# A change to a kernel

A Trainium2 kernel in Tile for eight cores. Each change is traced through the code before it is run; then its result is given, and at the end why.

## The inputs

From the reference program:

~~~python
D_MODEL = 1024
BATCH = 1
SEQ = 256
DEPTH = 1
HEAD_DIM = 64
NSA_HEADS = 8
NSA_KV_GROUPS = 2
NSA_REP = NSA_HEADS // NSA_KV_GROUPS
CMP_BLOCK = 32
CMP_STRIDE = 16
CMP_HIDDEN = 128
SLC_BLOCK = 64
SLC_TOP = 16
NSA_WINDOW = 512
NSA_QBLOCK = 64
FORCE_SCORE = 1.0e4
DIL_CONFIGS = ((128, 1), (512, 4), (2048, 16))
DIL_GROUPS = 3
DIL_HEADS_PER_GROUP = 4
DIL_HEADS = DIL_GROUPS * DIL_HEADS_PER_GROUP
DIL_QBLOCK = 128
D_FF = 2816
CONV_WIDTH = 3
RMS_EPS = 1e-6
NEG_INF = -1e30
D_IN = (NSA_HEADS * HEAD_DIM + 6 * NSA_KV_GROUPS * HEAD_DIM + 3 * NSA_HEADS
        + 3 * DIL_HEADS * HEAD_DIM + 2 * D_MODEL)
kernel_name = "hybrid_nsa_dilated_gated_merge"
_drawn_inputs = setup_float32
def setup_float32(seed: int = 0) -> dict:
    key = jax.random.key(0)
    ks = jax.random.split(key, 20)
    f = jnp.float32
    dh = HEAD_DIM
    def nrm(k, shape, scale):
        return jax.random.normal(k, shape, f) * scale
    return {
        "x": jax.random.normal(ks[0], (BATCH, SEQ, D_MODEL), f),
        "g_mix": 1.0 + nrm(ks[1], (DEPTH, D_MODEL), 0.01),
        "w_in": nrm(ks[2], (DEPTH, D_MODEL, D_IN), D_MODEL ** -0.5),
        "pe_cmp_k": nrm(ks[3], (DEPTH, CMP_BLOCK, dh), 0.1),
        "w_cmp_k1": nrm(ks[4], (DEPTH, CMP_BLOCK * dh, CMP_HIDDEN), (CMP_BLOCK * dh) ** -0.5),
        "w_cmp_k2": nrm(ks[5], (DEPTH, CMP_HIDDEN, dh), CMP_HIDDEN ** -0.5),
        "pe_cmp_v": nrm(ks[6], (DEPTH, CMP_BLOCK, dh), 0.1),
        "w_cmp_v1": nrm(ks[7], (DEPTH, CMP_BLOCK * dh, CMP_HIDDEN), (CMP_BLOCK * dh) ** -0.5),
        "w_cmp_v2": nrm(ks[8], (DEPTH, CMP_HIDDEN, dh), CMP_HIDDEN ** -0.5),
        "w_proj_nsa": nrm(ks[9], (DEPTH, NSA_HEADS * dh, D_MODEL), (NSA_HEADS * dh) ** -0.5),
        "w_proj_dil": nrm(ks[10], (DEPTH, DIL_HEADS_PER_GROUP * dh, D_MODEL), (DIL_HEADS_PER_GROUP * dh) ** -0.5),
        "w_out": nrm(ks[11], (DEPTH, D_MODEL, D_MODEL), D_MODEL ** -0.5),
        "g_ffn": 1.0 + nrm(ks[12], (DEPTH, D_MODEL), 0.01),
        "w_up": nrm(ks[13], (DEPTH, D_MODEL, 2 * D_FF), D_MODEL ** -0.5),
        "conv_w": nrm(ks[14], (DEPTH, CONV_WIDTH, D_FF), CONV_WIDTH ** -0.5),
        "conv_b": nrm(ks[15], (DEPTH, D_FF), 0.01),
        "w_down": nrm(ks[16], (DEPTH, D_FF, D_MODEL), D_FF ** -0.5),
        "g_final": 1.0 + nrm(ks[17], (D_MODEL,), 0.01),
    }
def setup_float32(seed=0):
    import zlib
    import numpy as np
    out = dict(_drawn_inputs(seed))
    spreads = {}
    factors = {'g_mix': 8.0,
     'pe_cmp_k': 8.0,
     'pe_cmp_v': 9.743,
     'g_ffn': 30.866,
     'conv_b': 41.613,
     'g_final': 33.064}
    for name, (base, spread) in spreads.items():
        noise = np.random.default_rng([zlib.crc32(name.encode()), seed]).standard_normal(out[name].shape)
        drawn = base * np.exp(spread * noise) if base else spread * noise
        out[name] = __import__('jax').numpy.asarray(drawn.astype(out[name].dtype))
    for name, factor in factors.items():
        out[name] = (out[name] * factor).astype(out[name].dtype)
    return out
def setup_inputs():
    return {k: jnp.asarray(v).astype(jnp.bfloat16) for k, v in setup_float32(0).items()}
~~~

## The kernel

This version passes the check below. Parts that the changes do not touch are left out, as marked.

~~~python
import ml_dtypes
import numpy as np
import concourse.bass as bass
from concourse import mybir
BF = mybir.dt.bfloat16
FH = mybir.dt.float16
F32 = mybir.dt.float32
ACTF = mybir.ActivationFunctionType
ALU = mybir.AluOpType
AX = mybir.AxisListType
GROUPS = [list(range(8))]
BIG = 1.0e30
EPS = 1e-6
DIL = ((128, 1), (512, 4), (2048, 16))
DBASE = 1304
def input_shard_spec():
    ax = ("core_a", "core_b", "hbm")
    return {
        "w_cmp_k1": (None, ax[1:], None),
        "w_cmp_v1": (None, ax[1:], None),
        "pe_cmp_k": (None, ax[1:], None),
        "pe_cmp_v": (None, ax[1:], None),
# ... lines 23 to 48 left out
    tab = np.zeros((8, 128, 20), np.float32)
# ... lines 50 to 62 left out
def kernel(tc, ins, outs):
    nc = tc.nc
    V, A, T, G, S = nc.vector, nc.scalar, nc.tensor, nc.gpsimd, nc.sync
# ... lines 66 to 72 left out
    pid = S.partition_id()
# ... lines 74 to 81 left out
    gg_v = pid_v // 4
    coff_v = (pid_v % 4) * 8
    with tc.sbuf_pool(name="sb", bufs=1) as sb, tc.psum_pool(name="ps", bufs=1) as psp:
        def st(name, shape, dt=BF):
            return sb.tile(shape, dt, name=name)
        def ps(shape, dt=F32, tag="ps", bufs=5):
            return psp.tile(shape, dt, name=tag, tag=tag, bufs=bufs)
        def ld(name, shape, src, dt=BF, eng=S):
            t = st(name, shape, dt)
            eng.dma_start(out=t[:], in_=src)
            return t
# ... lines 93 to 95 left out
        S.dma_start(out=x_sb[:, 0, :], in_=xin[:, 0, :])
        A.dma_start(out=x_sb[:, 1, :], in_=xin[:, 1, :])
# ... lines 98 to 101 left out
        idh = ld("idh", [128, 128], idh_d[:, :], FH, A)
        gmix_b = ld("gmix_b", [128, 8], ins["g_mix"][0].rearrange("(p k) -> p k", p=128), BF, A)
        wcb = st("wcb", [128, 8, 2, 64])
        S.dma_start(out=wcb[:, :, 0, :], in_=win[:, :, bass.ds(512 + gg * 64, 64)])
        S.dma_start(out=wcb[:, :, 1, :], in_=win[:, :, bass.ds(640 + gg * 64, 64)])
        tab = ld("tab", [128, 20], tab_d[bass.ds(pid, 1), :, :].rearrange("o p c -> (o p) c"), F32)
# ... lines 108 to 116 left out
        wk = ld("wk", [128, 8, 64], win[:, :, bass.ds(768 + ss * 256 + gg * 64, 64)])
# ... lines 118 to 122 left out
        S.dma_start(out=md[:], in_=md_d[bass.ds(ss, 1), :, :, :].rearrange("o p g k -> (o p) g k"))
        w2 = {n: ld("w2" + n, [128, 64], ins[f"w_cmp_{n}2"][0]) for n in "kv"}
        mcmp = ld("mcmp", [128, 2, 32], mcmp_d[:, :, :])
        def after(dma, what):
            tc.add_manual_dep(dma.ins, what.ins.name, mybir.DependencyInfo(mybir.DependencyClass.Sync, mybir.DependencyReason.DATA),
                              reason="late load")
        wvg = st("wvg", [128, 8, 134])
        wm = st("wm", [128, 8, 2, 128])
        cwr = st("cwr", [4, 352])
        wup = st("wup", [128, 8, 2, 352])
        wupi = ins["w_up"][0].rearrange("(k p) c -> p k c", p=128)
        def load_wup(h, j):
            return S.dma_start(out=wup[:, 2 * h:2 * h + 2, j, :], in_=wupi[:, 2 * h:2 * h + 2, bass.ds(2816 * j + pid * 352, 352)])
        wo = st("wo", [128, 8, 128])
        wo_src = ins["w_out"][0].rearrange("(p k) c -> p k c", p=128)
        def loads_mid(what):
            late = []
            def lda(t, src):
                late.append(S.dma_start(out=t, in_=src))
            lda(wvg[:, :, 128:134], win[:, :, bass.ds(1280 + pp * 6, 6)])
            lda(wvg[:, :, 0:64], win[:, :, bass.ds(896 + ss * 256 + gg * 64, 64)])
            lda(wvg[:, :, 64:128], win[:, :, bass.ds(DBASE + 2048 + pp * 64, 64)])
            for j in (1, 0):
                for h in range(2):
                    lda(wm[:, 4 * h:4 * h + 4, j, :], win[:, 4 * h:4 * h + 4, bass.ds(3608 + 1024 * j + pid * 128, 128)])
            wdl = st("wdl", [64, 4, 128])
            wna = st("wna", [128, 4, 128])
            gffn_b = st("gffn_b", [128, 1])
            lda(gffn_b[:], ins["g_ffn"][0].rearrange("(p o) -> p o", o=1))
            lda(cwr[0:3, :], ins["conv_w"][0])
            lda(cwr[3:4, :], ins["conv_b"][:, :])
            lda(wdl[:], ins["w_proj_dil"][0].rearrange("(k p) c -> p k c", p=64))
            lda(wna[:], ins["w_proj_nsa"][0].rearrange("(k p) c -> p k c", p=128))
            for h in range(2):
                lda(wo[:, 4 * h:4 * h + 4, :], wo_src[:, 4 * h:4 * h + 4, :])
            late.append(load_wup(0, 0))
            late.append(load_wup(1, 0))
            for d in late:
                after(d, what)
            return wdl, wna, gffn_b
        GC = st("GC", [128, 8, 30], F32)
        GD = st("GD", [64, 8, 256], FH)
# ... lines 165 to 168 left out
        GS = st("GS", [128, 8, 2], F32)
        G4 = [st(f"G4_{i}", [128, 8, 256]) for i in range(2)] + [st(f"G4_{2 + t}", [128, 6, 128]) for t in range(2)]
        GF = [st(f"GF_{t}", [128, 8, 1], F32) for t in range(2)]
        G5 = [st(f"G5_{t}", [128, 8, 128]) for t in range(2)]
        every = [GC, GD, G1b, *G1, *G2, *G3, GS, *G4, *GF, *G5]
        with tc.collective(replica_groups=GROUPS, shared_outs=[e[:] for e in every], sems=len(every)) as cc:
            sems = iter(cc.sems)
            def gather(dst, payload):
                sem = next(sems)
                cc.remote_dma_broadcast_einops(dst[:], payload, remote_sem=sem, repeat="R p f -> S p R f")
                cc.wait_inc(sem, 16, acquire=[dst[:]])
            def gather_rows(dst, payload, k):
                sem = next(sems)
                cc.remote_dma_broadcast_einops(dst[:], payload, remote_sem=sem, repeat="R (a k) f -> S (R a) k f", sizes={"k": k})
                cc.wait_inc(sem, 16, acquire=[dst[:]])
            def a2a(dst, payload):
                sem = next(sems)
                cc.remote_dma_broadcast_einops(dst[:], payload, remote_sem=sem, rearrange="R P S F -> S P R F")
                cc.wait_inc(sem, 16, acquire=[dst[:]])
            def warm(n, src, w=256, tag="ps"):
                j = ps([128, 256], tag=tag, bufs=5 if tag == "ps" else 1)
                for _ in range(n):
                    T.matmul(j[:, 0:w], src[:, 0:128], src[:, 0:w], start=True, stop=True)
            E = mybir.EngineType
# ... lines 193 to 206 left out
            gmix = st("gmix", [128, 8], F32)
            Vp = st("Vp", [128, 2, 4, 192], FH)
            hdk = st("hdk", [128, 32])
            hdv = st("hdv", [128, 4, 32])
            ones = st("ones", [128, 128])
            onesh = st("onesh", [128, 128], FH)
            dg = st("dg", [128, 5, 128], FH)
            usb = st("usb", [128, 3, 258])
            z8 = st("z8", [128, 8], F32)
# ... lines 216 to 236 left out
                    pt = [ps([128, 5, 128], tag="sd", bufs=1), ps([128, 3, 128])]
                    dv = [(0, 5, pt[0])]
                else:
                    pt = [ps([128, 4, 128]), ps([128, 3, 128]), ps([128, 1, 128], tag="acc", bufs=1)]
# ... lines 241 to 255 left out
            G.memset(usb[:, :, 0:2], 0.0)
            def proj(out_ap, w_of_k):
                for t in range(2):
                    for k in range(8):
                        T.matmul(out_ap[:, t * 128:(t + 1) * 128], w_of_k(k), hT[t][:, k, :], start=(t == 0 and k == 0),
                                 stop=(t == 1 and k == 7), skip_group_check=True)
            def projh(out_ap, w_of_k, t):
                for k in range(8):
                    T.matmul(out_ap, w_of_k(k), hT[t][:, k, :], start=(k == 0), stop=(k == 7))
            X = st("X", [128, 8, 15], FH)
# ... lines 266 to 269 left out
            def hidden():
                for kv in range(2):
                    r = slice(64 * kv, 64 * kv + 64)
                    ph = ps([128, 15])
                    for l in range(8):
                        T.matmul(ph[:], w1[r, l, :], X[r, l, :], start=(l == 0), stop=(l == 7))
                    A.activation(payc[:, 15 * kv:15 * kv + 15], ph[:], ACTF.Copy)
                gather(GC, payc[:])
            def blk_mm(j):
                pb = [ps([128, 128]) for t in range(2)]
                for t in range(2):
                    projh(pb[t][:], lambda k: wblk[:, k, j * 128:(j + 1) * 128], t)
                return pb
            def blk_out(j, pb):
                last = None
                for hh in range(2):
                    r = slice(64 * hh, 64 * hh + 64)
                    s0, s1 = (pb[t][r, :].rearrange("p (o f) -> p o f", o=1).to_broadcast([64, 2, 128]) for t in range(2))
                    A.activation(payd[:, j, hh, :, 0:128], s0, ACTF.Copy, scale=tab[r, 12:13])
                    last = V.tensor_scalar(payd[:, j, hh, :, 128:256], s1, tab[r, 12:13], None, ALU.mult)
                return last
# ... lines 291 to 302 left out
            wdl, wna, gffn_b = loads_mid(gate)
            G.memset(Vp[:], 0.0)
            G.memset(ones[:], 1.0 / 1024)
            G.memset(onesh[:], 1.0)
            sps = [ps([128, 2, 128 * (t + 1)]) for t in range(2)]
            def bias(t):
                n = 128 * (t + 1)
                for i in range(2):
                    T.matmul(sps[t][:, i, :], dg[:, i, :], mc[:, 256 - n:256], start=(i == 0), stop=False, skip_group_check=True)
            pk = ps([64, 256])
            proj(pk[:], lambda k: wk[:, k, :])
            kT = st("kT", [64, 256], FH)
            A.activation(kT[:], pk[:], ACTF.Copy)
            z = st("z", [128, 2, 15], F32)
            V.tensor_reduce(z[:], GC[:, bass.ds(gg_v * 4, 4), :].rearrange("p r (a b) -> p a b r", a=2), AX.X, ALU.add)
            z2 = st("z2", [128, 2, 15], F32)
            V.tensor_tensor(z2[:], z[:], z[:], ALU.mult)
            V.tensor_scalar(z2[:], z2[:], 0.044715, 1.0, ALU.mult, ALU.add)
            V.tensor_tensor(z2[:], z2[:], z[:], ALU.mult)
            Q = [st(f"Q{t}", [64, 2, 128], FH) for t in range(2)]
            nm = [st(f"nm{t}", [128, 2], F32) for t in range(2)]
            P = [st(f"P{t}", [128, 2, 128 * (t + 1)], FH) for t in range(2)]
            l = [st(f"l{t}", [128, 2], F32) for t in range(2)]
            for t in range(2):
                pq = ps([128, 128])
                projh(pq[:], lambda k: wq[:, k, :], t)
                bias(t)
                for i in range(2):
                    A.activation(Q[t][:, i, :], pq[64 * i:64 * i + 64, :], ACTF.Copy, scale=0.125)
            A.activation(z2[:], z2[:], ACTF.Tanh, scale=0.7978845608028654)
            for t in range(2):
                n = 128 * (t + 1)
                for i in range(2):
                    T.matmul(sps[t][:, i, :], Q[t][:, i, :], kT[:, :n], start=False, stop=True, skip_group_check=True)
                V.tensor_reduce(nm[t][:], sps[t][:], AX.X, ALU.max, negate=True)
                if t == 0:
                    V.scalar_tensor_tensor(hdk[:, 0:15], z2[:, 0, :], 1.0, z[:, 0, :], ALU.add, ALU.mult)
            sd = ps([128, 3, 256], tag="sd", bufs=1)
            def dbias(g):
                T.matmul(sd[:, g, :], dg[:, 2 + g, :], md[:, g, :], start=(g != 1), stop=False, skip_group_check=True)
            for g in range(3):
                dbias(g)
            for g in range(3):
                T.matmul(sd[:, g, :], GD[:, g, bass.ds(ss_pe * 128, 128)], GD[:, 3 + g, :], start=False, stop=True, skip_group_check=True)
            pkc = ps([64, 32])
            T.matmul(pkc[:], w2["k"][:], hdk[:], start=True, stop=True)
            kcT = st("kcT", [64, 32], FH)
            for t in range(2):
                for i in range(2):
                    A.activation(P[t][:, i, :], sps[t][:, i, :], ACTF.Exp, bias=nm[t][:, i:i + 1], accum_out=l[t][:, i:i + 1])
                if t == 0:
                    A.activation(kcT[:], pkc[:], ACTF.Copy, scale=0.5)
            pg = ps([128, 2, 6])
            for t in range(2):
                for k in range(8):
                    T.matmul(pg[:, t, :], hT[t][:, k, :], wvg[:, k, 128:134], start=(k == 0), stop=(k == 7), skip_group_check=True)
            tg = st("tg", [128, 2, 6], F32)
            A.activation(tg[:], pg[:], ACTF.Tanh, scale=0.5)
            sc = ps([128, 4, 32])
            for j in range(4):
                T.matmul(sc[:, j, :], dg[:, j // 2, :], mcmp[:, j % 2, :], start=(j == 0), stop=False, skip_group_check=True)
            for j in range(4):
                T.matmul(sc[:, j, :], Q[j % 2][:, j // 2, :], kcT[:], start=False, stop=True, skip_group_check=True)
            pvt = ps([128, 2, 2, 64], FH)
            for b in range(2):
                for g in range(2):
                    T.transpose(pvt[:, b, g, :], GD[:, 6 + g, b * 128:(b + 1) * 128], idh[0:64, 0:64])
            vc_s = st("vc_s", [128, 64])
            gw = st("gw", [128, 2, 2], F32)
            gcm = st("gcm", [128, 2, 2], F32)
            G.tensor_scalar(gw[:], tg[:, :, bass.ds(1 + ss_g, 4)][:, :, 0:4:3], 1.0, 0.5, ALU.add, ALU.mult)
            G.tensor_scalar(gcm[:].rearrange("p i t -> p t i"), tg[:, :, 0:6:3], 1.0, None, ALU.add)
            G.tensor_tensor(gcm[:].rearrange("p i t -> p (i t)"), gcm[:].rearrange("p i t -> p (i t)"), tab[:, 8:12], ALU.mult)
            pvs = []
            for t in range(2):
                pv = ps([128, 128])
                pvs.append(pv)
                for k in range(8):
                    T.matmul(pv[:], hT[t][:, k, :], wvg[:, k, 0:128], start=(k == 0), stop=(k == 7))
            nmd = st("nmd", [128, 1], F32)
            r = [st(f"r{t}", [128, 2], F32) for t in range(2)]
            mcx = st("mcx", [128, 4], F32)
            sc_s = st("sc_s", [128, 4, 32], F32)
            sc_e = st("sc_e", [128, 4, 32], F32)
            V.tensor_reduce(nmd[:], sd[:], AX.XY, ALU.max, negate=True)
            Pd = st("Pd", [128, 3, 256], FH)
            ld_ = st("ld_", [128, 1], F32)
            A.activation(Pd[:], sd[:], ACTF.Exp, bias=nmd[:], accum_out=ld_[:])
            for t in range(2):
                V.reciprocal(r[t][:], l[t][:])
            V.tensor_reduce(mcx[:], sc[:], AX.X, ALU.max)
            V.tensor_tensor(sc_s[:], sc[:], mcx[:].rearrange("p (a o) -> p a o", o=1).to_broadcast([128, 4, 32]), ALU.subtract)
            A.activation(sc_e[:], sc_s[:], ACTF.Exp)
            A.activation(Vp[:, :, 1:3, 64:128], pvt[:], ACTF.Copy)
            for t in range(2):
                A.activation(Vp[:, t, 0:4:3, 64:128], pvs[t][:].rearrange("p (a b) -> p a b", a=2), ACTF.Copy)
            D = [st(f"D{t}", [128, 2, 128], FH) for t in range(2)]
            PT = [st(f"PT{t}", [128, 2, 128 * (t + 1)], FH) for t in range(2)]
            def nsa_d(t, eng):
                for i in range(2):
                    eng.tensor_scalar(D[t][:, i, :], idh[:], r[t][:, i:i + 1], gw[:, t, i:i + 1], ALU.mult, ALU.mult)
            nsa_d(1, G)
            nsa_d(0, V)
            V.reciprocal(ld_[:], ld_[:])
            Dd = st("Dd", [128, 128], FH)
            V.tensor_scalar(Dd[:], idh[:], ld_[:], None, ALU.mult)
            lc = st("lc", [128, 4], F32)
            V.tensor_reduce(lc[:], sc_e[:], AX.X, ALU.add)
            V.scalar_tensor_tensor(hdv[:, :, 0:15], z2[:, 1:2, :].to_broadcast([128, 4, 15]), 1.0,
                                   z[:, 1:2, :].to_broadcast([128, 4, 15]), ALU.add, ALU.mult)
            V.reciprocal(lc[:], lc[:])
            Pc = st("Pc", [128, 4, 32], FH)
            sg = st("sg", [128, 2, 256], F32)
            pzs = {}
            def merge_mm(j, ts=(0, 1), ks=range(8)):
                if j not in pzs:
                    pzs[j] = ps([128, 256])
                for t in ts:
                    for k in ks:
                        T.matmul(pzs[j][:, t * 128:(t + 1) * 128], wm[:, k, j, :], hT[t][:, k, :], start=(t == 0 and k == 0),
                                 stop=(t == 1 and k == 7), skip_group_check=True)
                return pzs[j]
            def merge_act(j, pz):
                A.activation(sg[:, j, :], pz[:], ACTF.Tanh, scale=0.5)
                G.tensor_scalar(sg[:, j, :], sg[:, j, :], 1.0, 0.5, ALU.add, ALU.mult)
            pps = {}
            def nsa_p(t):
                pps[t] = ps([128, 2, 128]) if t == 0 else ps([128, 4, 128], tag="sd", bufs=1)
                for i in range(2):
                    for b in range(t + 1):
                        T.matmul(pps[t][:, i * (t + 1) + b, :], P[t][:, i, b * 128:(b + 1) * 128], D[t][:, i, :],
                                 start=True, stop=True, skip_group_check=True)
            def nsa_pv(t):
                for i in range(2):
                    for b in range(t + 1):
                        T.matmul(O_ps[t][:], Vp[:, b, 0, 64 - 64 * i:192 - 64 * i],
                                 PT[t][:, i, b * 128:(b + 1) * 128], start=(i == 0 and b == 0), stop=False, skip_group_check=True)
            O_ps = [ps([128, 128], tag="acc", bufs=1)]
            nsa_p(0)
            merge_mm(1, (0,), range(4))
            ppd = [ps([128, 2, 256]), ps([128, 1, 256])]
            for g in range(3):
                for b in range(2):
                    T.matmul(ppd[g // 2][:, g % 2, b * 128:(b + 1) * 128], Pd[:, g, b * 128:(b + 1) * 128], Dd[:], start=True, stop=True,
                             skip_group_check=True)
            nsa_p(1)
            pvc = ps([128, 64])
            T.matmul(pvc[:], hdv[:].rearrange("p a b -> p (a b)"), w2["v"][:], start=True, stop=True)
            merge_mm(1, (0,), range(4, 8))
            A.activation(PT[0][:], pps[0][:], ACTF.Copy)
            PTd = [st(f"PTd{g}", [128, 2, 128], FH) for g in range(3)]
            V.tensor_copy(PTd[0][:].rearrange("p a b -> p (a b)"), ppd[0][:, 0, :])
            V.tensor_tensor(lc[:], lc[:], gcm[:].rearrange("p a b -> p (a b)"), ALU.mult)
            V.tensor_tensor(Pc[:], sc_e[:], lc[:].rearrange("p (a o) -> p a o", o=1).to_broadcast([128, 4, 32]), ALU.mult)
            V.tensor_copy(PTd[1][:].rearrange("p a b -> p (a b)"), ppd[0][:, 1, :])
            A.activation(vc_s[:], pvc[:], ACTF.Copy)
            VC = st("VC", [128, 2, 2, 64])
            G.tensor_tensor(VC[:], vc_s[:].rearrange("p (a b c) -> p a b c", a=1, b=1).to_broadcast([128, 2, 2, 64]),
                            tab[:, 13:17].rearrange("p (a b c) -> p a b c", a=2, b=2).to_broadcast([128, 2, 2, 64]), ALU.mult)
            A.activation(PTd[2][:].rearrange("p a b -> p (a b)"), ppd[1][:, 0, :], ACTF.Copy)
            A.activation(PT[1][:].rearrange("p i (b q) -> p (i b) q", b=2), pps[1][:], ACTF.Copy)
            nsa_pv(0)
            ptc = ps([128, 128], FH)
            T.transpose(ptc[:], Pc[:].rearrange("p a b -> p (a b)"), idh[:])
            PTc = st("PTc", [128, 128], FH)
            V.tensor_copy(PTc[:], ptc[:])
            Od = ps([64, 128])
            for n, g in enumerate((0, 2, 1)):
                for b in range(2):
                    T.matmul(Od[:], Vp[:, b, 1 + g, 64:128], PTd[g][:, b, :], start=(n == 0 and b == 0), stop=(n == 2 and b == 1))
            pay1b = st("pay1b", [64, 128])
            A.activation(pay1b[:], Od[:], ACTF.Copy)
            gather(G1b, pay1b[:])
            O_ps.append(ps([128, 128]))
            T.matmul(O_ps[0][:], VC[:, 0, :, :], PTc[:], start=False, stop=True, skip_group_check=True)
            nsa_pv(1)
            T.matmul(O_ps[1][:], VC[:, 1, :, :], PTc[:], start=False, stop=True, skip_group_check=True)
            pay1 = [st(f"pay1_{t}", [128, 128]) for t in range(2)]
            V.tensor_copy(pay1[0][:], O_ps[0][:])
            gather(G1[0], pay1[0][:])
            gate = A.activation(pay1[1][:], O_ps[1][:], ACTF.Copy)
            gather(G1[1], pay1[1][:])
            pz1 = merge_mm(1, (1,))
            merge_act(1, pz1)
            pz0 = merge_mm(0)
            merge_act(0, pz0)
            A.activation(dmy[:, 2:3], sg[:, 0, 0:1], ACTF.Gelu_apprx_tanh)
            for h, j in ((2, 0), (3, 0), (0, 1), (1, 1)):
                after(load_wup(h, j), gate)
            gffn = st("gffn", [128, 1], F32)
            G.tensor_copy(gffn[:], gffn_b[:])
            mb = st("mb", [128, 256], F32)
            ma = st("ma", [128, 256], F32)
# ... lines 496 to 502 left out
            for t in range(2):
                h = slice(t * 128, t * 128 + 128)
                ya = ps([128, 128])
                for R in range(8):
                    T.matmul(ya[:], wna[:, R // 2, :], G1[t][:, R, :], start=(R == 0), stop=(R == 7))
                V.tensor_tensor(ma[:, h], ya[:], sg[:, 0, h], ALU.mult)
                gate2 = V.tensor_tensor(mixed[t][:], ma[:, h], mb[:, h], ALU.add)
                gather_rows(G2[t], mixed[t][:], 8)
            for h, j in ((2, 1), (3, 1)):
                after(load_wup(h, j), gate2)
            pcw = ps([128, 3, 4])
            for i in range(3):
                src = cwr[:, 0:256].rearrange("q (c two) -> q two c", two=2)[:, i, :] if i < 2 else cwr[:, 256:352]
# ... lines 516 to 532 left out
            for t in range(2):
                for R in range(8):
                    T.matmul(x1p[t][:], wo[:, R, :], G2[t][:, R, :], start=False, stop=(R == 7), skip_group_check=True)
                V.tensor_scalar(pay3[t][:], x1p[t][:], gffn[:], None, ALU.mult)
                gather(G3[t], pay3[t][:])
                A.activation(sq1[:, t * 128:(t + 1) * 128], x1p[t][:], ACTF.Square)
            warm(9, mixed[1], 128)
            for t in range(2):
                T.matmul(psq[:, t:t + 1], sq1[:, t * 128:(t + 1) * 128], ones[:, 0:1], start=True, stop=True)
                A.activation(x1T[:, t * 128:(t + 1) * 128], x1p[t][:], ACTF.Copy)
            gate = V.tensor_scalar(pays[:], psq[:], EPS / 8, None, ALU.add)
            gather(GS, pays[:])
            y = [ps([128, 128], tag="acc", bufs=1), ps([128, 128], tag="sd", bufs=1)]
# ... lines 546 to 565 left out
            Rb = st("Rb", [128, 256], F32)
            def wsl(i, k, j):
                if i < 2:
                    return wup[:, k, j, 0:256].rearrange("p (c two) -> p two c", two=2)[:, i, :]
                return wup[:, k, j, 256:352]
            M = (128, 128, 96)
            up, gp, cp = {}, {}, {}
            def mm3(o, i, j, ts=(0, 1), own=False):
                for t in ts:
                    for k in range(8):
                        T.matmul(o[:M[i], t * 128:(t + 1) * 128], wsl(i, k, j), G3[t][:, k, :],
                                 start=((own or t == 0) and k == 0), stop=((own or t == 1) and k == 7), skip_group_check=True)
            def do_u(i):
                V.tensor_tensor(usb[:M[i], i, 2:258], up[i][:M[i], :], Rb[:M[i], :], ALU.mult)
            def do_conv(i):
                cp[i] = ps([128, 256])
                m = M[i]
                for j in range(3):
                    T.matmul(cp[i][:m, :], cdg[:m, 3 * i + j, :m], usb[:m, i, j:j + 256], start=(j == 0), stop=(j == 2))
            ge = [st(f"ge{i}", [128, 256], F32) for i in range(3)]
            gr = [st(f"gr{i}", [128, 256], F32) for i in range(3)]
            act = [st(f"act{i}", [128, 256]) for i in range(3)]
            def do_gr(i, h=slice(0, 256)):
                V.tensor_tensor(gr[i][:M[i], h], gp[i][:M[i], h], Rb[:M[i], h], ALU.mult)
            def do_act(i, h=slice(0, 256)):
                m = M[i]
                A.activation(ge[i][:m, h], cp[i][:m, h], ACTF.Gelu_apprx_tanh, bias=cw[:m, i, 3:4])
                V.tensor_tensor(act[i][:m, h], gr[i][:m, h], ge[i][:m, h], ALU.mult)
            def act_v(i):
                do_gr(i)
                do_act(i)
                gather(G4[i], act[i][:])
            for i in range(3):
                up[i] = ps([128, 256])
                if i < 2:
                    gp[i] = ps([128, 256])
                if i == 0:
                    mm3(up[0], 0, 0, (0,))
                    mm3(gp[0], 0, 1, (0,))
                    mm3(up[0], 0, 0, (1,))
                    mm3(gp[0], 0, 1, (1,))
                    for t in range(2):
                        T.matmul(rb_ps[:, t * 128:(t + 1) * 128], onesh[:], D2[:, t, :], start=True, stop=True)
                    V.tensor_copy(Rb[:], rb_ps[:])
                    do_u(0)
                elif i == 1:
                    mm3(up[1], 1, 0)
                    do_conv(0)
                    do_gr(0)
                    do_u(1)
                    do_act(0)
                    gather(G4[0], act[0][:])
                    mm3(gp[1], 1, 1)
                    do_conv(1)
                    act_v(1)
                else:
                    mm3(up[2], 2, 0)
                    do_u(2)
            gpt = [ps([128, 256]) for t in range(2)]
            for t in range(2):
                h = slice(t * 128, t * 128 + 128)
# ... lines 627 to 662 left out
            def fnorm(t):
                V.scalar_tensor_tensor(j8[:, t, :], GF[t][:, :, 0], EPS / 8, z8[:], ALU.add, ALU.add, accum_out=sf[:, 2 * t:2 * t + 1])
                A.activation(sf[:, 2 * t + 1:2 * t + 2], sf[:, 2 * t:2 * t + 1], ACTF.Sqrt)
            def fout(t, h):
                c = slice(512 * h, 512 * h + 512)
                V.tensor_scalar(fin[:, t, c].rearrange("p (r c) -> p r c", r=4), G5[t][:, 4 * h:4 * h + 4, :], sr[:, t:t + 1], None, ALU.mult)
                S.dma_start(out=out[0, t * 128:(t + 1) * 128, c], in_=fin[:, t, c])
# ... lines 670 to 679 left out
~~~

## The check

Each version is built for the chip and then run in the instruction-level simulator with its race detector on. The run must end, and the outputs must be finite and agree with the reference within bounds. A version can fail by a data race, a semaphore race, a deadlock, NaN or inf, wrong values, a read of memory that it has not written, or a refusal by the build. The simulator fills memory that was never written with NaN and refuses most reads of bytes that still belong to an earlier tile. Tile gives a tile its slot at its first write; tiles of one tag take their slots in the order in which the code first writes them, while other ready work may be reordered; a deadlock over slots is found when the kernel is built.

## Change 1, to the kernel above

~~~diff
--- before.py
+++ after.py
@@ -129,10 +129,13 @@
         wvg = st("wvg", [128, 8, 134])
         wm = st("wm", [128, 8, 2, 128])
         cwr = st("cwr", [4, 352])
-        wup = st("wup", [128, 8, 2, 352])
+        wupA = st("wupA", [128, 8, 2, 256])
+        wupB = st("wupB", [128, 8, 2, 96])
         wupi = ins["w_up"][0].rearrange("(k p) c -> p k c", p=128)
-        def load_wup(h, j):
-            return S.dma_start(out=wup[:, 2 * h:2 * h + 2, j, :], in_=wupi[:, 2 * h:2 * h + 2, bass.ds(2816 * j + pid * 352, 352)])
+        def load_a(h, j):
+            return S.dma_start(out=wupA[:, 4 * h:4 * h + 4, j, :], in_=wupi[:, 4 * h:4 * h + 4, bass.ds(2816 * j + pid * 352, 256)])
+        def load_b(j):
+            return S.dma_start(out=wupB[:, :, j, :], in_=wupi[:, :, bass.ds(2816 * j + 256 + pid * 352, 96)])
         wo = st("wo", [128, 8, 128])
         wo_src = ins["w_out"][0].rearrange("(p k) c -> p k c", p=128)
         def loads_mid(what):
@@ -153,10 +156,6 @@
             lda(cwr[3:4, :], ins["conv_b"][:, :])
             lda(wdl[:], ins["w_proj_dil"][0].rearrange("(k p) c -> p k c", p=64))
             lda(wna[:], ins["w_proj_nsa"][0].rearrange("(k p) c -> p k c", p=128))
-            for h in range(2):
-                lda(wo[:, 4 * h:4 * h + 4, :], wo_src[:, 4 * h:4 * h + 4, :])
-            late.append(load_wup(0, 0))
-            late.append(load_wup(1, 0))
             for d in late:
                 after(d, what)
             return wdl, wna, gffn_b
@@ -208,6 +207,7 @@
             Vp = st("Vp", [128, 2, 4, 192], FH)
             hdk = st("hdk", [128, 32])
             hdv = st("hdv", [128, 4, 32])
+            hdvf = st("hdvf", [128, 15], F32)
             ones = st("ones", [128, 128])
             onesh = st("onesh", [128, 128], FH)
             dg = st("dg", [128, 5, 128], FH)
@@ -304,114 +304,129 @@
             G.memset(Vp[:], 0.0)
             G.memset(ones[:], 1.0 / 1024)
             G.memset(onesh[:], 1.0)
-            sps = [ps([128, 2, 128 * (t + 1)]) for t in range(2)]
+            sps = [None, None]
             def bias(t):
                 n = 128 * (t + 1)
+                sps[t] = ps([128, 2, n])
                 for i in range(2):
                     T.matmul(sps[t][:, i, :], dg[:, i, :], mc[:, 256 - n:256], start=(i == 0), stop=False, skip_group_check=True)
-            pk = ps([64, 256])
-            proj(pk[:], lambda k: wk[:, k, :])
-            kT = st("kT", [64, 256], FH)
-            A.activation(kT[:], pk[:], ACTF.Copy)
-            z = st("z", [128, 2, 15], F32)
-            V.tensor_reduce(z[:], GC[:, bass.ds(gg_v * 4, 4), :].rearrange("p r (a b) -> p a b r", a=2), AX.X, ALU.add)
-            z2 = st("z2", [128, 2, 15], F32)
-            V.tensor_tensor(z2[:], z[:], z[:], ALU.mult)
-            V.tensor_scalar(z2[:], z2[:], 0.044715, 1.0, ALU.mult, ALU.add)
-            V.tensor_tensor(z2[:], z2[:], z[:], ALU.mult)
             Q = [st(f"Q{t}", [64, 2, 128], FH) for t in range(2)]
+            kT = [st(f"kT{t}", [64, 128], FH) for t in range(2)]
             nm = [st(f"nm{t}", [128, 2], F32) for t in range(2)]
             P = [st(f"P{t}", [128, 2, 128 * (t + 1)], FH) for t in range(2)]
             l = [st(f"l{t}", [128, 2], F32) for t in range(2)]
-            for t in range(2):
+            r = [st(f"r{t}", [128, 2], F32) for t in range(2)]
+            def k_proj(t):
+                pk = ps([64, 128])
+                projh(pk[:], lambda k: wk[:, k, :], t)
+                A.activation(kT[t][:], pk[:], ACTF.Copy)
+            def q_mm(t):
                 pq = ps([128, 128])
                 projh(pq[:], lambda k: wq[:, k, :], t)
-                bias(t)
+                return pq
+            def q_out(t, pq):
                 for i in range(2):
                     A.activation(Q[t][:, i, :], pq[64 * i:64 * i + 64, :], ACTF.Copy, scale=0.125)
-            A.activation(z2[:], z2[:], ACTF.Tanh, scale=0.7978845608028654)
-            for t in range(2):
-                n = 128 * (t + 1)
+            def score(t):
                 for i in range(2):
-                    T.matmul(sps[t][:, i, :], Q[t][:, i, :], kT[:, :n], start=False, stop=True, skip_group_check=True)
-                V.tensor_reduce(nm[t][:], sps[t][:], AX.X, ALU.max, negate=True)
-                if t == 0:
-                    V.scalar_tensor_tensor(hdk[:, 0:15], z2[:, 0, :], 1.0, z[:, 0, :], ALU.add, ALU.mult)
+                    for b in range(t + 1):
+                        T.matmul(sps[t][:, i, b * 128:(b + 1) * 128], Q[t][:, i, :], kT[b][:], start=False, stop=(b == t), skip_group_check=True)
+            def pexp(t, i):
+                A.activation(P[t][:, i, :], sps[t][:, i, :], ACTF.Exp, bias=nm[t][:, i:i + 1], accum_out=l[t][:, i:i + 1])
+            k_proj(0)
+            pq = q_mm(0)
+            bias(0)
+            q_out(0, pq)
+            z = st("z", [128, 2, 15], F32)
+            z2 = st("z2", [128, 2, 15], F32)
+            V.tensor_reduce(z[:], GC[:, bass.ds(gg_v * 4, 4), :].rearrange("p r (a b) -> p a b r", a=2), AX.X, ALU.add)
+            k_proj(1)
+            score(0)
+            V.tensor_tensor(z2[:], z[:], z[:], ALU.mult)
+            V.tensor_scalar(z2[:], z2[:], 0.044715, 1.0, ALU.mult, ALU.add)
+            V.tensor_reduce(nm[0][:], sps[0][:], AX.X, ALU.max, negate=True)
+            V.tensor_tensor(z2[:], z2[:], z[:], ALU.mult)
             sd = ps([128, 3, 256], tag="sd", bufs=1)
-            def dbias(g):
+            for g in range(3):
                 T.matmul(sd[:, g, :], dg[:, 2 + g, :], md[:, g, :], start=(g != 1), stop=False, skip_group_check=True)
             for g in range(3):
-                dbias(g)
-            for g in range(3):
                 T.matmul(sd[:, g, :], GD[:, g, bass.ds(ss_pe * 128, 128)], GD[:, 3 + g, :], start=False, stop=True, skip_group_check=True)
+            pexp(0, 0)
+            A.activation(z2[:], z2[:], ACTF.Tanh, scale=0.7978845608028654)
+            pexp(0, 1)
+            V.scalar_tensor_tensor(hdk[:, 0:15], z2[:, 0, :], 1.0, z[:, 0, :], ALU.add, ALU.mult)
+            nmd = st("nmd", [128, 1], F32)
+            V.tensor_reduce(nmd[:], sd[:], AX.XY, ALU.max, negate=True)
+            pq = q_mm(1)
+            bias(1)
+            q_out(1, pq)
             pkc = ps([64, 32])
             T.matmul(pkc[:], w2["k"][:], hdk[:], start=True, stop=True)
             kcT = st("kcT", [64, 32], FH)
-            for t in range(2):
-                for i in range(2):
-                    A.activation(P[t][:, i, :], sps[t][:, i, :], ACTF.Exp, bias=nm[t][:, i:i + 1], accum_out=l[t][:, i:i + 1])
-                if t == 0:
-                    A.activation(kcT[:], pkc[:], ACTF.Copy, scale=0.5)
-            pg = ps([128, 2, 6])
-            for t in range(2):
-                for k in range(8):
-                    T.matmul(pg[:, t, :], hT[t][:, k, :], wvg[:, k, 128:134], start=(k == 0), stop=(k == 7), skip_group_check=True)
-            tg = st("tg", [128, 2, 6], F32)
-            A.activation(tg[:], pg[:], ACTF.Tanh, scale=0.5)
+            A.activation(kcT[:], pkc[:], ACTF.Copy, scale=0.5)
             sc = ps([128, 4, 32])
             for j in range(4):
                 T.matmul(sc[:, j, :], dg[:, j // 2, :], mcmp[:, j % 2, :], start=(j == 0), stop=False, skip_group_check=True)
+            score(1)
+            V.reciprocal(r[0][:], l[0][:])
+            V.tensor_reduce(nm[1][:], sps[1][:], AX.X, ALU.max, negate=True)
             for j in range(4):
                 T.matmul(sc[:, j, :], Q[j % 2][:, j // 2, :], kcT[:], start=False, stop=True, skip_group_check=True)
+            Pd = st("Pd", [128, 3, 256], FH)
+            ld_ = st("ld_", [128, 1], F32)
+            A.activation(Pd[:], sd[:], ACTF.Exp, bias=nmd[:], accum_out=ld_[:])
             pvt = ps([128, 2, 2, 64], FH)
             for b in range(2):
                 for g in range(2):
                     T.transpose(pvt[:, b, g, :], GD[:, 6 + g, b * 128:(b + 1) * 128], idh[0:64, 0:64])
-            vc_s = st("vc_s", [128, 64])
+            pvs = []
+            for t in range(2):
+                pv = ps([128, 134])
+                pvs.append(pv)
+                for k in range(8):
+                    T.matmul(pv[:], hT[t][:, k, :], wvg[:, k, :], start=(k == 0), stop=(k == 7))
+            mcx = st("mcx", [128, 4], F32)
+            sc_s = st("sc_s", [128, 4, 32], F32)
+            sc_e = st("sc_e", [128, 4, 32], F32)
+            V.tensor_reduce(mcx[:], sc[:], AX.X, ALU.max)
+            V.reciprocal(ld_[:], ld_[:])
+            Dd = st("Dd", [128, 128], FH)
+            V.tensor_scalar(Dd[:], idh[:], ld_[:], None, ALU.mult)
+            V.tensor_tensor(sc_s[:], sc[:], mcx[:].rearrange("p (a o) -> p a o", o=1).to_broadcast([128, 4, 32]), ALU.subtract)
+            G.tensor_tensor(hdvf[:], z2[:, 1, :], z[:, 1, :], ALU.mult)
+            G.tensor_tensor(hdvf[:], hdvf[:], z[:, 1, :], ALU.add)
+            G.tensor_copy(hdv[:, :, 0:15], hdvf[:].rearrange("p (o f) -> p o f", o=1).to_broadcast([128, 4, 15]))
+            pexp(1, 0)
+            tg = st("tg", [128, 2, 6], F32)
+            for t in range(2):
+                A.activation(tg[:, t, :], pvs[t][:, 128:134], ACTF.Tanh, scale=0.5)
+            pexp(1, 1)
+            A.activation(Vp[:, :, 1:3, 64:128], pvt[:], ACTF.Copy)
+            A.activation(sc_e[:], sc_s[:], ACTF.Exp)
+            V.reciprocal(r[1][:], l[1][:])
             gw = st("gw", [128, 2, 2], F32)
             gcm = st("gcm", [128, 2, 2], F32)
             G.tensor_scalar(gw[:], tg[:, :, bass.ds(1 + ss_g, 4)][:, :, 0:4:3], 1.0, 0.5, ALU.add, ALU.mult)
-            G.tensor_scalar(gcm[:].rearrange("p i t -> p t i"), tg[:, :, 0:6:3], 1.0, None, ALU.add)
-            G.tensor_tensor(gcm[:].rearrange("p i t -> p (i t)"), gcm[:].rearrange("p i t -> p (i t)"), tab[:, 8:12], ALU.mult)
-            pvs = []
-            for t in range(2):
-                pv = ps([128, 128])
-                pvs.append(pv)
-                for k in range(8):
-                    T.matmul(pv[:], hT[t][:, k, :], wvg[:, k, 0:128], start=(k == 0), stop=(k == 7))
-            nmd = st("nmd", [128, 1], F32)
-            r = [st(f"r{t}", [128, 2], F32) for t in range(2)]
-            mcx = st("mcx", [128, 4], F32)
-            sc_s = st("sc_s", [128, 4, 32], F32)
-            sc_e = st("sc_e", [128, 4, 32], F32)
-            V.tensor_reduce(nmd[:], sd[:], AX.XY, ALU.max, negate=True)
-            Pd = st("Pd", [128, 3, 256], FH)
-            ld_ = st("ld_", [128, 1], F32)
-            A.activation(Pd[:], sd[:], ACTF.Exp, bias=nmd[:], accum_out=ld_[:])
-            for t in range(2):
-                V.reciprocal(r[t][:], l[t][:])
-            V.tensor_reduce(mcx[:], sc[:], AX.X, ALU.max)
-            V.tensor_tensor(sc_s[:], sc[:], mcx[:].rearrange("p (a o) -> p a o", o=1).to_broadcast([128, 4, 32]), ALU.subtract)
-            A.activation(sc_e[:], sc_s[:], ACTF.Exp)
-            A.activation(Vp[:, :, 1:3, 64:128], pvt[:], ACTF.Copy)
-            for t in range(2):
-                A.activation(Vp[:, t, 0:4:3, 64:128], pvs[t][:].rearrange("p (a b) -> p a b", a=2), ACTF.Copy)
             D = [st(f"D{t}", [128, 2, 128], FH) for t in range(2)]
             PT = [st(f"PT{t}", [128, 2, 128 * (t + 1)], FH) for t in range(2)]
             def nsa_d(t, eng):
                 for i in range(2):
                     eng.tensor_scalar(D[t][:, i, :], idh[:], r[t][:, i:i + 1], gw[:, t, i:i + 1], ALU.mult, ALU.mult)
-            nsa_d(1, G)
-            nsa_d(0, V)
-            V.reciprocal(ld_[:], ld_[:])
-            Dd = st("Dd", [128, 128], FH)
-            V.tensor_scalar(Dd[:], idh[:], ld_[:], None, ALU.mult)
-            lc = st("lc", [128, 4], F32)
-            V.tensor_reduce(lc[:], sc_e[:], AX.X, ALU.add)
-            V.scalar_tensor_tensor(hdv[:, :, 0:15], z2[:, 1:2, :].to_broadcast([128, 4, 15]), 1.0,
-                                   z[:, 1:2, :].to_broadcast([128, 4, 15]), ALU.add, ALU.mult)
-            V.reciprocal(lc[:], lc[:])
-            Pc = st("Pc", [128, 4, 32], FH)
+            nsa_d(0, G)
+            G.tensor_scalar(gcm[:].rearrange("p i t -> p t i"), tg[:, :, 0:6:3], 1.0, None, ALU.add)
+            G.tensor_tensor(gcm[:].rearrange("p i t -> p (i t)"), gcm[:].rearrange("p i t -> p (i t)"), tab[:, 8:12], ALU.mult)
+            pps = {}
+            def nsa_p(t):
+                pps[t] = ps([128, 2, 128]) if t == 0 else ps([128, 4, 128], tag="sd", bufs=1)
+                for i in range(2):
+                    for b in range(t + 1):
+                        T.matmul(pps[t][:, i * (t + 1) + b, :], P[t][:, i, b * 128:(b + 1) * 128], D[t][:, i, :],
+                                 start=True, stop=True, skip_group_check=True)
+            def nsa_pv(t):
+                for i in range(2):
+                    for b in range(t + 1):
+                        T.matmul(O_ps[t][:], Vp[:, b, 0, 64 - 64 * i:192 - 64 * i],
+                                 PT[t][:, i, b * 128:(b + 1) * 128], start=(i == 0 and b == 0), stop=False, skip_group_check=True)
             sg = st("sg", [128, 2, 256], F32)
             pzs = {}
             def merge_mm(j, ts=(0, 1), ks=range(8)):
@@ -425,47 +440,36 @@
             def merge_act(j, pz):
                 A.activation(sg[:, j, :], pz[:], ACTF.Tanh, scale=0.5)
                 G.tensor_scalar(sg[:, j, :], sg[:, j, :], 1.0, 0.5, ALU.add, ALU.mult)
-            pps = {}
-            def nsa_p(t):
-                pps[t] = ps([128, 2, 128]) if t == 0 else ps([128, 4, 128], tag="sd", bufs=1)
-                for i in range(2):
-                    for b in range(t + 1):
-                        T.matmul(pps[t][:, i * (t + 1) + b, :], P[t][:, i, b * 128:(b + 1) * 128], D[t][:, i, :],
-                                 start=True, stop=True, skip_group_check=True)
-            def nsa_pv(t):
-                for i in range(2):
-                    for b in range(t + 1):
-                        T.matmul(O_ps[t][:], Vp[:, b, 0, 64 - 64 * i:192 - 64 * i],
-                                 PT[t][:, i, b * 128:(b + 1) * 128], start=(i == 0 and b == 0), stop=False, skip_group_check=True)
-            O_ps = [ps([128, 128], tag="acc", bufs=1)]
-            nsa_p(0)
-            merge_mm(1, (0,), range(4))
             ppd = [ps([128, 2, 256]), ps([128, 1, 256])]
-            for g in range(3):
+            for g in (0, 2, 1):
                 for b in range(2):
                     T.matmul(ppd[g // 2][:, g % 2, b * 128:(b + 1) * 128], Pd[:, g, b * 128:(b + 1) * 128], Dd[:], start=True, stop=True,
                              skip_group_check=True)
-            nsa_p(1)
+            PTd = [st(f"PTd{g}", [128, 2, 128], FH) for g in range(3)]
+            V.tensor_copy(PTd[0][:].rearrange("p a b -> p (a b)"), ppd[0][:, 0, :])
+            A.activation(PTd[2][:].rearrange("p a b -> p (a b)"), ppd[1][:, 0, :], ACTF.Copy)
+            nsa_d(1, V)
+            V.tensor_copy(PTd[1][:].rearrange("p a b -> p (a b)"), ppd[0][:, 1, :])
+            for t in range(2):
+                A.activation(Vp[:, t, 0:4:3, 64:128], pvs[t][:, 0:128].rearrange("p (a b) -> p a b", a=2), ACTF.Copy)
+            lc = st("lc", [128, 4], F32)
+            Pc = st("Pc", [128, 4, 32], FH)
+            V.tensor_reduce(lc[:], sc_e[:], AX.X, ALU.add)
+            V.reciprocal(lc[:], lc[:])
+            V.tensor_tensor(lc[:], lc[:], gcm[:].rearrange("p a b -> p (a b)"), ALU.mult)
+            V.tensor_tensor(Pc[:], sc_e[:], lc[:].rearrange("p (a o) -> p a o", o=1).to_broadcast([128, 4, 32]), ALU.mult)
             pvc = ps([128, 64])
             T.matmul(pvc[:], hdv[:].rearrange("p a b -> p (a b)"), w2["v"][:], start=True, stop=True)
-            merge_mm(1, (0,), range(4, 8))
-            A.activation(PT[0][:], pps[0][:], ACTF.Copy)
-            PTd = [st(f"PTd{g}", [128, 2, 128], FH) for g in range(3)]
-            V.tensor_copy(PTd[0][:].rearrange("p a b -> p (a b)"), ppd[0][:, 0, :])
-            V.tensor_tensor(lc[:], lc[:], gcm[:].rearrange("p a b -> p (a b)"), ALU.mult)
-            V.tensor_tensor(Pc[:], sc_e[:], lc[:].rearrange("p (a o) -> p a o", o=1).to_broadcast([128, 4, 32]), ALU.mult)
-            V.tensor_copy(PTd[1][:].rearrange("p a b -> p (a b)"), ppd[0][:, 1, :])
+            vc_s = st("vc_s", [128, 64])
             A.activation(vc_s[:], pvc[:], ACTF.Copy)
             VC = st("VC", [128, 2, 2, 64])
             G.tensor_tensor(VC[:], vc_s[:].rearrange("p (a b c) -> p a b c", a=1, b=1).to_broadcast([128, 2, 2, 64]),
                             tab[:, 13:17].rearrange("p (a b c) -> p a b c", a=2, b=2).to_broadcast([128, 2, 2, 64]), ALU.mult)
-            A.activation(PTd[2][:].rearrange("p a b -> p (a b)"), ppd[1][:, 0, :], ACTF.Copy)
+            nsa_p(1)
             A.activation(PT[1][:].rearrange("p i (b q) -> p (i b) q", b=2), pps[1][:], ACTF.Copy)
-            nsa_pv(0)
-            ptc = ps([128, 128], FH)
-            T.transpose(ptc[:], Pc[:].rearrange("p a b -> p (a b)"), idh[:])
-            PTc = st("PTc", [128, 128], FH)
-            V.tensor_copy(PTc[:], ptc[:])
+            O_ps = [ps([128, 128], tag="acc", bufs=1)]
+            nsa_p(0)
+            A.activation(PT[0][:], pps[0][:], ACTF.Copy)
             Od = ps([64, 128])
             for n, g in enumerate((0, 2, 1)):
                 for b in range(2):
@@ -473,8 +477,13 @@
             pay1b = st("pay1b", [64, 128])
             A.activation(pay1b[:], Od[:], ACTF.Copy)
             gather(G1b, pay1b[:])
+            ptc = ps([128, 128], FH)
+            T.transpose(ptc[:], Pc[:].rearrange("p a b -> p (a b)"), idh[:])
+            PTc = st("PTc", [128, 128], FH)
+            V.tensor_copy(PTc[:], ptc[:])
+            nsa_pv(0)
+            T.matmul(O_ps[0][:], VC[:, 0, :, :], PTc[:], start=False, stop=True, skip_group_check=True)
             O_ps.append(ps([128, 128]))
-            T.matmul(O_ps[0][:], VC[:, 0, :, :], PTc[:], start=False, stop=True, skip_group_check=True)
             nsa_pv(1)
             T.matmul(O_ps[1][:], VC[:, 1, :, :], PTc[:], start=False, stop=True, skip_group_check=True)
             pay1 = [st(f"pay1_{t}", [128, 128]) for t in range(2)]
@@ -487,8 +496,10 @@
             pz0 = merge_mm(0)
             merge_act(0, pz0)
             A.activation(dmy[:, 2:3], sg[:, 0, 0:1], ACTF.Gelu_apprx_tanh)
-            for h, j in ((2, 0), (3, 0), (0, 1), (1, 1)):
-                after(load_wup(h, j), gate)
+            for h in range(2):
+                after(S.dma_start(out=wo[:, 4 * h:4 * h + 4, :], in_=wo_src[:, 4 * h:4 * h + 4, :]), gate)
+            for h in range(2):
+                after(load_a(h, 0), gate)
             gffn = st("gffn", [128, 1], F32)
             G.tensor_copy(gffn[:], gffn_b[:])
             mb = st("mb", [128, 256], F32)
@@ -508,8 +519,7 @@
                 V.tensor_tensor(ma[:, h], ya[:], sg[:, 0, h], ALU.mult)
                 gate2 = V.tensor_tensor(mixed[t][:], ma[:, h], mb[:, h], ALU.add)
                 gather_rows(G2[t], mixed[t][:], 8)
-            for h, j in ((2, 1), (3, 1)):
-                after(load_wup(h, j), gate2)
+            after(load_a(0, 1), gate2)
             pcw = ps([128, 3, 4])
             for i in range(3):
                 src = cwr[:, 0:256].rearrange("q (c two) -> q two c", two=2)[:, i, :] if i < 2 else cwr[:, 256:352]
@@ -533,9 +543,12 @@
             for t in range(2):
                 for R in range(8):
                     T.matmul(x1p[t][:], wo[:, R, :], G2[t][:, R, :], start=False, stop=(R == 7), skip_group_check=True)
-                V.tensor_scalar(pay3[t][:], x1p[t][:], gffn[:], None, ALU.mult)
+                gate3 = V.tensor_scalar(pay3[t][:], x1p[t][:], gffn[:], None, ALU.mult)
                 gather(G3[t], pay3[t][:])
                 A.activation(sq1[:, t * 128:(t + 1) * 128], x1p[t][:], ACTF.Square)
+            after(load_a(1, 1), gate3)
+            for j in range(2):
+                after(load_b(j), gate3)
             warm(9, mixed[1], 128)
             for t in range(2):
                 T.matmul(psq[:, t:t + 1], sq1[:, t * 128:(t + 1) * 128], ones[:, 0:1], start=True, stop=True)
@@ -566,8 +579,8 @@
             Rb = st("Rb", [128, 256], F32)
             def wsl(i, k, j):
                 if i < 2:
-                    return wup[:, k, j, 0:256].rearrange("p (c two) -> p two c", two=2)[:, i, :]
-                return wup[:, k, j, 256:352]
+                    return wupA[:, k, j, :].rearrange("p (c two) -> p two c", two=2)[:, i, :]
+                return wupB[:, k, j, :]
             M = (128, 128, 96)
             up, gp, cp = {}, {}, {}
             def mm3(o, i, j, ts=(0, 1), own=False):
@@ -595,32 +608,27 @@
                 do_gr(i)
                 do_act(i)
                 gather(G4[i], act[i][:])
-            for i in range(3):
-                up[i] = ps([128, 256])
-                if i < 2:
-                    gp[i] = ps([128, 256])
-                if i == 0:
-                    mm3(up[0], 0, 0, (0,))
-                    mm3(gp[0], 0, 1, (0,))
-                    mm3(up[0], 0, 0, (1,))
-                    mm3(gp[0], 0, 1, (1,))
-                    for t in range(2):
-                        T.matmul(rb_ps[:, t * 128:(t + 1) * 128], onesh[:], D2[:, t, :], start=True, stop=True)
-                    V.tensor_copy(Rb[:], rb_ps[:])
-                    do_u(0)
-                elif i == 1:
-                    mm3(up[1], 1, 0)
-                    do_conv(0)
-                    do_gr(0)
-                    do_u(1)
-                    do_act(0)
-                    gather(G4[0], act[0][:])
-                    mm3(gp[1], 1, 1)
-                    do_conv(1)
-                    act_v(1)
-                else:
-                    mm3(up[2], 2, 0)
-                    do_u(2)
+            up[0] = ps([128, 256])
+            up[1] = ps([128, 256])
+            for t in range(2):
+                mm3(up[0], 0, 0, (t,))
+                mm3(up[1], 1, 0, (t,))
+            for t in range(2):
+                T.matmul(rb_ps[:, t * 128:(t + 1) * 128], onesh[:], D2[:, t, :], start=True, stop=True)
+            V.tensor_copy(Rb[:], rb_ps[:])
+            do_u(0)
+            do_u(1)
+            gp[0] = ps([128, 256])
+            mm3(gp[0], 0, 1)
+            do_conv(0)
+            act_v(0)
+            gp[1] = ps([128, 256])
+            mm3(gp[1], 1, 1)
+            do_conv(1)
+            act_v(1)
+            up[2] = ps([128, 256])
+            mm3(up[2], 2, 0)
+            do_u(2)
             gpt = [ps([128, 256]) for t in range(2)]
             for t in range(2):
                 h = slice(t * 128, t * 128 + 128)
~~~

### Trace

**Step 1. The hunks, in order.**
- 129: `wup` (8·2·352 bf16, 11264 bytes a partition) becomes `wupA` (8192) and `wupB` (3072); `load_a` and `load_b` replace `load_wup`.
- 153: the `wo` loads and two `wup` loads leave `loads_mid`.
- 208: new `hdvf`, [128, 15] F32.
- 304: K, Q and scores are split by t (`kT` list, `sps` written in `bias`); `sd`, `pkc`, `sc`, `pvt` and `pv` move; `pg` folds into `pv` [128, 134]; `hdv` is built on GpSimd; `nsa_p` and `nsa_pv` are defined earlier.
- 425: the block of transposed-probability products is reordered; two `merge_mm` calls go.
- 473: the `ptc`, `O_ps` work moves after the G1b gather.
- 487, 508, 533: `wo`, `load_a`, `load_b` are issued behind `gate`, `gate2`, `gate3`.
- 566, 595: `wsl` reads the two new tiles; the `up`/`gp` sequence is unrolled.

**Step 2. Weight coverage.** Are all bytes of `wupA` and `wupB` written? `load_a(0, 0)` and `load_a(1, 0)` fill k 0–3 and 4–7 of j=0, with 256 columns from `pid * 352`. `load_a(0, 1)` and `load_a(1, 1)` do j=1. `load_b(0)` and `load_b(1)` fill all eight k with the 96 columns from `256 + pid * 352`. The total is 352 columns, as before, and 8192 + 3072 = 11264 bytes. `wsl` reads `wupA[:, k, j, :]` for i = 0, 1 and `wupB[:, k, j, :]` for i = 2, so names and widths match. `wo` is filled by both halves in the 487 hunk, above the `x1p` matmuls that read it. Covered.

**Step 3. Scores in two key blocks.** `kT[0]` is written by `k_proj(0)` and `kT[1]` by `k_proj(1)`. `score(0)` reads block 0 only. `score(1)` writes columns 0:128 and 128:256 from `kT[0]` and `kT[1]`, both written above it. `bias(t)` opens the bank with `start=(i == 0)`; the i=1 matmul finds clear bits and overwrites; score matmuls add. By the Trainium skill's PSUM page, a start clears the bits of the whole bank per quadrant, and only one start occurs in each of these tiles. The arithmetic holds.

**Step 4. Does the `ps` tag, five slots, run out?** First writes in order: `pk`0, `pq`0, `sps[0]`, `pk`1, `pq`1, `sps[1]`, `pkc`, `sc`, `pvt`, `pv`0, `pv`1. At `pv`1 the tiles with readers still to come are `sps[1]`, `sc`, `pvt`, `pv`0 and `pv`1: five. `sps[0]` ends at `pexp(0, 1)`, `pq`1 at `q_out(1, pq)`, `pkc` at the `kcT` copy, all above. `ppd[0]` and `ppd[1]` need two more slots; `pexp(1, 1)` frees `sps[1]`, the `sc_s` subtraction frees `sc` and the `Vp` copy frees `pvt`, and none of these depends on `ppd`. Next come `pvc`, `pps[0]`, `Od`, `ptc` and `O_ps[1]`, each with an evacuation that does not need a later slot. `sd` passes to `pps[1]` after `A.activation(Pd[:], sd[:], ...)`. No cycle appears.

**Step 5. New operands.** `hdvf` is z2·z + z, equal to the old (z2 + 1)·z, all in SBUF F32. GpSimd also runs `nsa_d(0, G)` on `idh`, `r`, `gw` and `D`, all SBUF. `tg` is filled from `pvs[t][:, 128:134]` by ScalarE, which may read PSUM. `wvg` has 134 columns and `pv` is 536 bytes, inside one bank. `r[0]` and `l[0]` are complete after both `pexp(0, i)`. Legal.

**Step 6. What did the removed `merge_mm` calls write?** The old code ran `merge_mm(1, (0,), range(4))` and `merge_mm(1, (0,), range(4, 8))`. Together they wrote `pzs[1][:, 0:128]`, k = 0..7, and the first carried `start=(t == 0 and k == 0)`, true once. Both lines are minus lines in the 425 hunk. Does an added line replace them? The plus lines in that hunk and in 473 call `nsa_p`, `nsa_d` and `nsa_pv`, and none calls `merge_mm`. The hunk at 487 shows `pz0 = merge_mm(0)` as context only.

**Step 7. The remaining call for j = 1.** The 473 hunk ends at old line 480 and new line 489; the next begins at 487 and 496. Six lines lie between, on both sides, so they are unaltered, and among them are `pz1 = merge_mm(1, (1,))` and `merge_act(1, pz1)`. Hand run: `1 not in pzs` is now true, so a fresh `ps([128, 256])` is made. The loop has t = 1 only, k = 0..7, and writes `pzs[1][:, 128:256]`. With t = 1, `start` is False for all eight matmuls; `stop` is true at k = 7. Columns 0:128 receive no write under this tile.

**Step 8. The reader.** `merge_act` runs `A.activation(sg[:, j, :], pz[:], ACTF.Tanh, scale=0.5)` over all 256 columns. Columns 0:128 are bytes of a `ps` slot that earlier tiles used, such as a projection or `ppd` tile, or bytes never written. The simulator refuses most reads of bytes that belong to an earlier tile and holds NaN where nothing was written. Does any line fill them in between? `pzs[1]` is private to `merge_mm`, and `merge_mm(0)` makes another tile. The left-out lines are unchanged and, in file order, come after `merge_act(1, pz1)` or before `merge_mm` is defined, so they cannot fill the half.

**Step 9. A second effect in the same tile.** Columns 128:256 have no start at all. By the PSUM page, a matmul without it adds wherever the bit is set, so it may add onto the slot's old data. On a chip such an add would give wrong numbers, but the read in step 8 stops the run by itself.

**Step 10. The FFN tail, briefly.** `up[0]`, `up[1]`, `gp[0]` and `cp[0]` have readers (`do_u`, `act_v`) placed before the next heavy demand. `rb_ps` is allocated in left-out lines; it is read by the `Rb` copy. Gathers take sems in the same order, G4[0] then G4[1]. Nothing earlier than step 8 fails here.

**Step 11. Weighing.** The first fault met is expected to be the Tanh over `pz1`, whose left half has no writer on any schedule. The lost start in step 9 is second. No slot cycle or illegal operand was found ahead of it, so the forecast is a refused read of bytes not written by this tile.

Verdict before the run: it reads memory that it has not written, or goes out of bounds (chance of passing: 3 in 100).

### Result

The version read memory that it had not written, or went out of bounds.

~~~text
concourse.bass_interp.WorkerFailure: Worker process crashed during simulation: 1 (exit code 1), 2 (exit code 1), 3 (exit code 1), 4 (exit code 1), 5 (exit code 1), 6 (exit code 1), 7 (exit code 1), 8 (exit code 1)
Worker 1 raised RuntimeError: Attempt to read data for psum tensor ps_617 (id: 37) accessed memory that's potentially conflicting with
- ps_544 (line 88, id: 28)
(The other workers' errors are in this exception's `raised`, and on stderr.)
~~~

## Trying a fix

Steps 6 to 8 found it: `ps_617` is the tile of `pz1`, `ps_544` an earlier tile of the same slot, and the Tanh reads the half that nothing writes. The call has to supply both halves, with the start that step 9 misses.

~~~diff
--- before.py
+++ after.py
@@ -492,5 +492,5 @@
             gate = A.activation(pay1[1][:], O_ps[1][:], ACTF.Copy)
             gather(G1[1], pay1[1][:])
-            pz1 = merge_mm(1, (1,))
+            pz1 = merge_mm(1)
             merge_act(1, pz1)
             pz0 = merge_mm(0)
~~~

With the default `ts` the tile gets columns 0:128 and 128:256, and the one start at t = 0, k = 0 clears its bank's bits, as in `merge_mm(0)`. No tile is added, so the slot sequence stays as traced. What remains is a fault that the early stop hid, such as a left-out reader of the split weights in the feed-forward part. The printed lines show none. Chance of passing: 85 in 100.

The patched version passed the check.

The pass confirms that the write of columns 0:128 together with its start ends the refusal; it does not separate the two, nor show which access was refused. The message prints `ps_617` and `ps_544` without variable names; that `ps_617` is the tile of `pz1` is inferred from the trace and from the patch, whose one changed line ends the refusal. This cures the fault and adds no wait beyond those of the restored matmuls (the patched version was not run on a chip). All that the change printed stays. Calling `merge_mm(1, (0,))` earlier, as the kernel did in two parts, is another place; it was not tried.

## Why change 1 failed

The rule that decides the case is the checker's, stated with the check: most reads of bytes that still belong to an earlier tile are refused, and by the message this one was. Before the change, the two removed calls wrote columns 0:128 over k = 0..7, and the first carried the start for the bank.

A chip would be harmed: nothing there refuses the read, and `sg[:, 1, 0:128]` would come from stale PSUM (not run).

The trace in hindsight. The forecast was right, with the right cause; that the Tanh is the first access refused, as step 11 expects, is not shown by the message, which prints no instruction. Steps 6 to 8 decided it. Steps 4 and 10 found no slot cycle; the run reached this read, so the build did not refuse, and the patched version passed, which closes the doubts about slots, operands and the loads in the simulator only. The missing start of step 9 was real in the failing version and is gone in the patched version. Step 7 rested on lines that the kernel prints and the change's hunks do not; the repair's replaced line was found there and confirms them.

To carry over. When a change removes calls that fill part of a PSUM tile through a helper that makes the tile on first use, check that the remaining calls write every column the reader takes and, where they accumulate, that the first matmul into the tile still carries the start flag.
